# A change to a kernel

A Trainium2 kernel in Tile for eight cores. Each change is traced through the code before it is run; then its result is given, and at the end why.

## The inputs

From the reference program:

~~~python
D_MODEL = 1024
BATCH = 1
SEQ = 1024
DEPTH = 1
D_MIX = D_MODEL
D_POOL = D_MIX // 2
D_CONV = D_MIX - D_POOL
POOL_WINDOWS = (2, 4, 8, 16)
N_POOL_GROUPS = len(POOL_WINDOWS)
POOL_GROUP = D_POOL // N_POOL_GROUPS
CONV_WIDTH = 31
N_CONV_HEADS = 4
CONV_HEAD = D_CONV // N_CONV_HEADS
D_IN = D_POOL + 2 * D_CONV
N_GROUPS = 4
EXPERTS_PER_GROUP = 8
N_EXPERTS = N_GROUPS * EXPERTS_PER_GROUP
TOP_K_FINE = 2
D_EXPERT = D_MODEL // 2
MOE_BLOCK = 128
D_PLE = 256
LN_EPS = 1e-5
DN_ALPHA = (2 * DEPTH) ** 0.25
DN_BETA = (8 * DEPTH) ** -0.25
kernel_name = "hybrid_pool_conv_hmoe_deepnorm"
_drawn_inputs = setup_float32
def setup_float32(seed: int = 0) -> dict:
    key = jax.random.key(0)
    k = jax.random.split(key, 26)
    f32 = jnp.float32
    nrm = lambda kk, shape, s: jax.random.normal(kk, shape, f32) * s
    L = DEPTH
    return {
        "x": nrm(k[0], (BATCH, SEQ, D_MODEL), 1.0),
        "p": nrm(k[1], (DEPTH, BATCH, SEQ, D_PLE), 1.0),
        "w_in": nrm(k[2], (L, D_MODEL, D_IN), D_MODEL ** -0.5),
        "w_pool_mix": nrm(k[3], (L, N_POOL_GROUPS, POOL_GROUP, POOL_GROUP), POOL_GROUP ** -0.5),
        "pool_scale": 1.0 + nrm(k[4], (L, D_POOL), 0.1),
        "w_dw": nrm(k[5], (L, CONV_WIDTH, D_CONV), CONV_WIDTH ** -0.5),
        "b_dw": nrm(k[6], (L, D_CONV), 0.01),
        "conv_ln_g": 1.0 + nrm(k[7], (L, D_CONV), 0.05),
        "conv_ln_b": nrm(k[8], (L, D_CONV), 0.01),
        "w_out": nrm(k[9], (L, D_MIX, D_MODEL), D_MIX ** -0.5 * DN_BETA),
        "ln1_g": 1.0 + nrm(k[10], (L, D_MODEL), 0.05),
        "ln1_b": nrm(k[11], (L, D_MODEL), 0.01),
        "w_coarse": nrm(k[12], (L, D_MODEL, N_GROUPS), D_MODEL ** -0.5),
        "b_coarse": nrm(k[13], (L, N_GROUPS), 0.01),
        "w_fine": nrm(k[14], (L, D_MODEL, N_EXPERTS), D_MODEL ** -0.5),
        "b_fine": nrm(k[15], (L, N_EXPERTS), 0.01),
        "w_gate": nrm(k[16], (L, N_EXPERTS, D_MODEL, D_EXPERT), D_MODEL ** -0.5),
        "w_up": nrm(k[17], (L, N_EXPERTS, D_MODEL, D_EXPERT), D_MODEL ** -0.5),
        "w_down": nrm(k[18], (L, N_EXPERTS, D_EXPERT, D_MODEL), D_EXPERT ** -0.5 * DN_BETA),
        "ln2_g": 1.0 + nrm(k[19], (L, D_MODEL), 0.05),
        "ln2_b": nrm(k[20], (L, D_MODEL), 0.01),
        "w_ple_proj": nrm(k[21], (L, D_PLE, D_MODEL), D_PLE ** -0.5 * DN_BETA),
        "w_ple_gate": nrm(k[22], (L, D_MODEL, D_MODEL), D_MODEL ** -0.5),
        "ln3_g": 1.0 + nrm(k[23], (L, D_MODEL), 0.05),
        "ln3_b": nrm(k[24], (L, D_MODEL), 0.01),
    }
def setup_float32(seed=0):
    import zlib
    import numpy as np
    out = dict(_drawn_inputs(seed))
    spreads = {}
    factors = {'b_dw': 8.0,
     'conv_ln_g': 3.51,
     'conv_ln_b': 23.682,
     'ln1_b': 4.179,
     'b_coarse': 25.034,
     'b_fine': 25.139,
     'ln2_b': 6.087,
     'ln3_b': 5.698}
    for name, (base, spread) in spreads.items():
        noise = np.random.default_rng([zlib.crc32(name.encode()), seed]).standard_normal(out[name].shape)
        drawn = base * np.exp(spread * noise) if base else spread * noise
        out[name] = __import__('jax').numpy.asarray(drawn.astype(out[name].dtype))
    for name, factor in factors.items():
        out[name] = (out[name] * factor).astype(out[name].dtype)
    return out
def setup_inputs():
    return {k: jnp.asarray(v).astype(jnp.bfloat16) for k, v in setup_float32(0).items()}
~~~

## The kernel

This version passes the check below. Lines that stand in the diff are not repeated here, as marked.

~~~python
import concourse.bass as bass
import concourse.tile as tile
from concourse import mybir
BF = mybir.dt.bfloat16
F32 = mybir.dt.float32
I32 = mybir.dt.int32
U32 = mybir.dt.uint32
ACT = mybir.ActivationFunctionType
ALU = mybir.AluOpType
AX = mybir.AxisListType
ALPHA = 2.0 ** 0.25
EPS = 1e-5
NC = 8
T = 128
HALO = 30
XW = T + HALO
BLK = 16
GROUPS = [list(range(8))]
def input_shard_spec():
    return {"p": (None, None, ("core_a", "core_b", "hbm"), None)}
def kernel(tc, ins, outs):
    nc = tc.nc
    v, s, g, t = nc.vector, nc.scalar, nc.gpsimd, nc.tensor
    out = outs[0]
    sb_cm = tc.sbuf_pool(name="sb", bufs=1)
    ps_cm = tc.psum_pool(name="ps", bufs=1)
    dr_cm = None
    with sb_cm as sb, ps_cm as ps:
        def T_(shape, dt, name, tag=None, bufs=1):
            return sb.tile(shape, dt, name=name, tag=tag or name, bufs=bufs)
        def PA(shape, dt, name):
            return ps.tile(shape, dt, name=name, tag="A", bufs=4)
        def PC(name):
            return ps.tile([128, 512], F32, name=name, tag="C", bufs=4)
        sync_dep = mybir.DependencyInfo(mybir.DependencyClass.Sync, mybir.DependencyReason.DATA)
        chain = []
        def bulk(out, in_, depth=2, after=None):
            i = nc.sync.dma_start(out=out, in_=in_)
            if len(chain) >= depth:
                tc.add_manual_dep(i.ins, chain[-depth].ins.name, sync_dep, reason="bulk load depth")
            if after is not None:
                tc.add_manual_dep(i.ins, after.ins.name, sync_dep, reason="bulk load gate")
            chain.append(i)
            return i
        E = mybir.EngineType
        FIXED = {E.PE, E.DVE, E.Activation, E.Pool, E.SP}
        ms = tc.manual_schedule(engines=FIXED)
        ms.__enter__()
        w_in = ins["w_in"][0]
        win = [T_([128, 8, 512], BF, f"win{j}", tag=f"w3{j}") for j in range(3)]
        def load_win(j, h, eng=None):
            src = w_in[h * 512:(h + 1) * 512, j * 512:(j + 1) * 512].rearrange("(k p) c -> p k c", p=128)
            dst = win[j][:, 4 * h:4 * h + 4]
            if eng is not None:
                eng.dma_start(out=dst, in_=src)
            else:
                nc.sync.dma_start(out=dst, in_=src)
        wdw = T_([31, 512], BF, "wdw", tag="dw")
        nc.scalar.dma_start(out=wdw[:], in_=ins["w_dw"][0])
# ... lines 60 to 67 stand in the diff
        x2 = ins["x"][0]
        nc.sync.dma_start(out=x_sb[:], in_=x2[bass.ds(pid * T, T), :])
        hoff = (pid + 7) % 8
        nc.sync.dma_start(out=xh_sb[:], in_=x2[bass.ds(hoff * T + (T - HALO), HALO), :])
        load_win(2, 1)
        load_win(1, 0)
        load_win(1, 1)
        vec = T_([12, 128], BF, "vec")
        r = 0
        for nm in ("conv_ln_g", "conv_ln_b", "pool_scale"):
            nc.sync.dma_start(out=vec[r:r + 4, :], in_=ins[nm][0].rearrange("(r c) -> r c", c=128))
            r += 4
        load_win(0, 0)
        load_win(0, 1)
        wpm = T_([128, 4, 128], BF, "wpm")
        nc.sync.dma_start(out=wpm[:], in_=ins["w_pool_mix"][0].rearrange("g c d -> c g d"))
        wout = T_([128, 8, 1024], BF, "wout", tag="RC")
# ... lines 85 to 91 stand in the diff
                if j not in part:
                    continue
                dst = T_([128, k, 4096 // k], BF, f"e{le}{j}", tag=f"w{le}{j}")
                lst.append(dst)
                sv = ins[nm][0][bass.ds(pid + 8 * le, 1)].rearrange("o (k p) c -> p (o k) c", p=128)
# ... lines 97 to 118 stand in the diff
        ones = T_([1, 128], BF, "ones")
        v.memset(ones[:], 1.0)
        allones = T_([128, 128], BF, "allones")
        v.memset(allones[:], 1.0)
        aI = T_([128, 2, 128], BF, "aI")
        v.tensor_scalar(aI[:, 0], ident[:], ALPHA, None, ALU.mult)
        v.scalar_tensor_tensor(out=aI[:, 1], in0=ident[:], scalar=ALPHA, in1=aI[:, 0], op0=ALU.mult, op1=ALU.subtract)
        mhalf = T_([128, 1], F32, "mhalf")
        v.memset(mhalf[:], -0.5)
        dum = T_([128, 1], F32, "dum")
        s.activation(dum[:], mhalf[:], ACT.Silu)
        def warm(n):
            wz = PA([128, 4, 128], F32, "wz")
            for _ in range(n):
                t.matmul(wz[:], lhsT=ident[:], rhs=ident[:].unsqueeze(1).to_broadcast([128, 4, 128]), start=True, stop=True)
        cum = T_([128, 128], BF, "cum")
        g.memset(cum[:], 1.0)
        g.affine_select(out=cum[:], in_=cum[:], pattern=[[1, 128]], compare_op=ALU.is_gt, fill=0.0, base=0, channel_multiplier=-1)
        iot_i = T_([128, 32], I32, "iot_i")
        g.iota(iot_i[:], pattern=[[1, 32]], base=-256, channel_multiplier=0)
        tg_i = T_([128, 16], I32, "tg_i")
        g.iota(tg_i[:], pattern=[[1, 16]], base=1, channel_multiplier=0)
        invc = T_([128, 4, 128], F32, "invc", tag="sg", bufs=2)
        def rsqrt(dst, var):
            v.tensor_scalar(dst, var, EPS, None, ALU.add)
            g.tensor_tensor(dst, dst, mhalf[:], ALU.pow)
        warm(4)
        wdwT = T_([128, 4, 31], BF, "wdwT")
        pw = PA([128, 4, 32], BF, "pw")
        for m in range(4):
            t.transpose(pw[:, m, 0:31], wdw[:, m * 128:(m + 1) * 128], ident[0:31, 0:31])
        v.tensor_scalar(wdwT[:], pw[:, :, 0:31], 0.5, None, ALU.mult)
        warm(5)
        diag = [T_([128, 31, 128], BF, f"diag{m}", tag=f"RB{m}") for m in range(4)]
        def diag_pool(m, k0, k1):
            g.affine_select(out=diag[m][:, k0:k1], in_=wdwT[:, m, k0:k1].unsqueeze(2).to_broadcast([128, k1 - k0, 128]),
                            pattern=[[0, k1 - k0], [-1, 128]], compare_op=ALU.is_equal, fill=0.0, base=0, channel_multiplier=1)
        def diag_dve(m, k0, k1):
            v.tensor_tensor(diag[m][:, k0:k1], ident[:].unsqueeze(1).to_broadcast([128, k1 - k0, 128]),
# ... lines 158 to 165 stand in the diff
        v.tensor_scalar(pidf[:, 1:2], pidf[:, 0:1], 0.0, None, ALU.is_gt)
        xT = T_([128, 8, XW], BF, "xT", tag="c2")
        px = [PA([128, 4, 128], BF, "px") for _ in range(2)]
        for k in range(8):
            t.transpose(px[k // 4][:, k % 4], x_sb[:, k * 128:(k + 1) * 128], ident[:])
        v.tensor_copy(xT[:, 0:4, HALO:], px[0][:])
        s.copy(xT[:, 4:8, HALO:], px[1][:])
        pxh = PA([128, 8, 32], BF, "pxh")
        for k in range(8):
            t.transpose(pxh[:, k, 0:HALO], xh_sb[:, k * 128:(k + 1) * 128], ident[0:HALO, 0:HALO])
        v.tensor_scalar(xT[:, :, 0:HALO], pxh[:, :, 0:HALO], pidf[:, 1:2], None, ALU.mult)
        v.scalar_tensor_tensor(out=cum[:], in0=ident[:], scalar=-256.0, in1=cum[:], op0=ALU.mult, op1=ALU.add)
        iot = T_([128, 32], F32, "iot")
        v.tensor_copy(iot[:], iot_i[:])
        tg = T_([128, 16], F32, "tg")
        v.tensor_copy(tg[:], tg_i[:])
        v.tensor_scalar(pidf[:, 0:1], pidf[:, 0:1], 128.0, None, ALU.mult)
        for i, w in enumerate((2, 4, 8, 16)):
            v.tensor_scalar(invc[:, i, 0:16], tg[:], pidf[:, 0:1], float(w), ALU.add, ALU.min)
        v.reciprocal(invc[:, :, 0:16], invc[:, :, 0:16])
        diag_dve(3, 8, 16)
        tb = T_([128, 4, XW], F32, "tb", tag="d2")
        uT = T_([128, 4, XW], BF, "uT", tag="ut")
        up = T_([128, 4, XW], F32, "up", tag="e2")
        def zmm(j):
            pz = [PA([128, XW], F32, f"pz{m}") for m in range(4)]
            for h in range(2):
                for m in range(4):
                    for k in range(4 * h, 4 * h + 4):
                        t.matmul(pz[m][:], lhsT=win[j][:, k, m * 128:(m + 1) * 128], rhs=xT[:, k, :], start=(k == 0), stop=(k == 7))
            return pz
        pm = [PC("pm0"), PC("pm1")]
        for k in range(8):
            for q in range(2):
                t.matmul(pm[k // 4][:, (k % 4) * 128:(k % 4 + 1) * 128], lhsT=xT[:, k, HALO:], rhs=aI[:, q], start=(q == 0 and k % 4 == 0), stop=False)
        pz = zmm(2)
        for m in range(4):
            s.activation(tb[:, m], pz[m][:], ACT.Tanh, scale=0.5)
        pz = zmm(1)
        for m in range(4):
            v.scalar_tensor_tensor(out=uT[:, m], in0=tb[:, m], scalar=1.0, in1=pz[m][:], op0=ALU.add, op1=ALU.mult)
        diag_pool(2, 0, 31)
        diag_dve(3, 16, 31)
        pcs = {}
        st6 = T_([128, 4, 6], F32, "st6")
        mv = T_([128, 4, 2], F32, "mv")
        rs = T_([128, 4], F32, "rs")
# ... lines 213 to 219 stand in the diff
        pl = T_([128, 4, 128], F32, "pl", tag="sg", bufs=2)
        plb = T_([128, 4, 128], BF, "plb", tag="aT", bufs=2)
        def conv(m):
# ... lines 223 to 229 stand in the diff
            rsqrt(rs[:, m:m + 1], mv[:, m, 1:2])
        def head_apply(m):
            v.tensor_scalar(xh[:, m], pcs[m][:, 0:128], mv[:, m, 0:1], rs[:, m:m + 1], ALU.subtract, ALU.mult)
        def head_out(m):
            pt = PA([128, 128], BF, "pt")
            t.transpose(pt[:], xh[:, m], ident[:])
            s.activation(catT[:, 4 + m], pt[:], ACT.Silu, scale=vcol[:, m:m + 1], bias=vcol[:, 4 + m:5 + m])
        def mixmm(k, ns=(0, 1)):
            for n in ns:
                t.matmul(pm[n][:], lhsT=catT[:, k, :], rhs=wout[:, k, n * 512:(n + 1) * 512], start=False, stop=(k == 7))
        conv(0)
        pv = PA([128, 12], BF, "pv")
        t.transpose(pv[:], vec[:], ident[0:12, 0:12])
        v.tensor_copy(vcol[:], pv[:])
        pz = zmm(0)
        for m in range(4):
            s.copy(up[:, m], pz[m][:])
        head_stats(0)
        head_apply(0)
        conv(1)
        v.tensor_add(sa[:, :, 1:], up[:, :, 1:], up[:, :, :XW - 1])
        head_out(0)
        head_stats(1)
        v.tensor_add(s4[:, :, 3:], sa[:, 1:4, 3:], sa[:, 1:4, 1:XW - 2])
        head_apply(1)
        v.tensor_add(s8[:, :, 7:], s4[:, 1:3, 7:], s4[:, 1:3, 3:XW - 4])
        v.tensor_add(s16[:, :, 15:], s8[:, 1:2, 15:], s8[:, 1:2, 7:XW - 8])
        for i, src in enumerate((sa[:, 0], s4[:, 0], s8[:, 0], s16[:, 0])):
            v.tensor_mul(pl[:, i], src[:, HALO:], invc[:, i])
        v.tensor_sub(plb[:], pl[:], up[:, :, HALO:])
        conv(2)
        head_out(1)
        head_stats(2)
        head_apply(2)
        conv(3)
        pp = PA([128, 4, 128], F32, "pp")
        for i in range(4):
            t.matmul(pp[:, i], lhsT=wpm[:, i], rhs=plb[:, i], start=True, stop=True)
        head_out(2)
        v.tensor_tensor(catT[:, 0:4], pp[:], vcol[:, 8:12].unsqueeze(2).to_broadcast([128, 4, 128]), ALU.mult)
        gpk = T_([128, 8], F32, "gpk")
        g.tensor_copy(gpk[:], gbpk[:, 0])
        wrg = T_([128, 8, 36], F32, "wrg", tag="f2")
        g.tensor_tensor(wrg[:], wr[:], gpk[:].unsqueeze(2).to_broadcast([128, 8, 36]), ALU.mult)
        bbc = T_([128, 8, 128], BF, "bbc", tag="d2")
        g.tensor_copy(bbc[:], gbpk[:, 1].unsqueeze(2).to_broadcast([128, 8, 128]))
        wrh = T_([128, 2, 8, 36], BF, "wrh", tag="dw")
        mixmm(4)
        mixmm(5)
        head_stats(3)
        head_apply(3)
        for k in range(4):
            mixmm(k, (0,))
        mixmm(6, (0,))
        mixmm(0, (1,))
        head_out(3)
        v.tensor_copy(wrh[:, 0], wrg[:])
        v.tensor_tensor(wrh[:, 1], wrg[:], wrh[:, 0], ALU.subtract)
        mixmm(1, (1,))
        mixmm(2, (1,))
        mixmm(7, (0,))
# ... lines 291 to 303 stand in the diff
            for n in range(2):
                v.bn_stats(st[:, n], src[n][:])
            return finish_stats(st, mv1, tagp)
        def finish_stats(st, mv1, tagp):
            v.bn_aggr(mv1[:], st[:])
            r1 = T_([128, 2], F32, tagp + "rs")
            rsqrt(r1[:, 0:1], mv1[:, 1:2])
            v.tensor_scalar(r1[:, 1:2], mv1[:, 0:1], r1[:, 0:1], -1.0, ALU.mult, ALU.mult)
            return mv1, r1
        def ln_apply(dst, src, mv1, r1):
            v.tensor_scalar(dst[:, 0:512], src[0][:], mv1[:, 0:1], r1[:, 0:1], ALU.subtract, ALU.mult)
            s.activation(dst[:, 512:1024], src[1][:], ACT.Identity, scale=r1[:, 0:1], bias=r1[:, 1:2])
        mv1, r1 = ln_stats(pm, "l1")
        xb = T_([128, 1024], BF, "xb", tag="i2")
        ln_apply(xb, pm, mv1, r1)
        hb = []
# ... lines 320 to 326 stand in the diff
        v.tensor_copy(rbias[:], pbr[:])
# ... lines 328 to 341 stand in the diff
        v.tensor_reduce(cm[:, 0:1], L[:, 0:4], AX.X, ALU.max)
        ng = T_([128, 4], F32, "ng")
        v.tensor_scalar(ng[:], L[:, 0:4], cm[:, 0:1], -1e30, ALU.is_lt, ALU.mult)
        fm = T_([128, 4, 8], F32, "fm")
        v.tensor_tensor(fm[:], L[:, 4:36].rearrange("p (g j) -> p g j", g=4), ng[:].unsqueeze(2).to_broadcast([128, 4, 8]), ALU.add)
        fmf = fm[:].rearrange("p g j -> p (g j)")
        m8 = T_([128, 8], F32, "m8")
        v.max(m8[:], fmf)
        mask = T_([128, 32], BF, "mask")
        v.tensor_scalar(mask[:], fmf, m8[:, 1:2], None, ALU.is_ge)
        pp_ = PA([128, 32], F32, "ppos")
# ... lines 353 to 369 stand in the diff
        onehot(v, posv, 0, 1)
        s.copy(xs0[:, 0, :, 256:260], pcnt[:].rearrange("p (l S) -> p S l", S=8))
# ... lines 372 to 382 stand in the diff
                for j in range(2):
# ... lines 384 to 428 stand in the diff
            for dst, w in ((pg, wg[le]), (pu, wu[le])):
                for m in range(4):
                    for k in range(8):
                        if b == 0:
                            c = k * 32 + (le % 2) * BLK
                            rhs = xr0[:, le // 2, :, c:c + BLK]
                        else:
                            c = k * 64 + le * BLK
                            rhs = xr1[:, :, c:c + BLK]
                        t.matmul(dst[:, m], lhsT=w[:, k, m * 128:(m + 1) * 128], rhs=rhs, start=(k == 0), stop=(k == 7))
            sg = sb.tile([128, 512], F32, name="sg", tag="sg", bufs=2)
            s.activation(sg[:], pg[:].rearrange("p m c -> p (m c)"), ACT.Silu)
            aT = sb.tile([128, 4, 128], BF, name="aT", tag="aT", bufs=2)
            v.tensor_mul(aT[:].rearrange("p m c -> p (m c)"), sg[:], pu[:].rearrange("p m c -> p (m c)"))
            return aT
        def down(b, le, aT):
            u = b * 4 + le
            for n in range(2):
                py = PC("py")
                for k in range(4):
                    t.matmul(py[:], lhsT=aT[:, k], rhs=wd[le][:, k, n * 512:(n + 1) * 512], start=(k == 0), stop=(k == 3))
                if n == 0:
# ... lines 451 to 503 stand in the diff
            t.transpose(ppt[:, k], pt_sb[:, k * 128:(k + 1) * 128], ident[:])
        v.tensor_scalar(pT[:], ppt[:], 0.5, None, ALU.mult)
        ppj = [PC("ppj0"), PC("ppj1")]
# ... lines 507 to 516 stand in the diff
        warm(9)
        mv2, r2 = ln_stats(pco, "l2")
        xb2 = T_([128, 1024], BF, "xb2", tag="w02")
        ln_apply(xb2, pco, mv2, r2)
        py2 = [PA([128, 4, 128], BF, "py2") for _ in range(2)]
        for k in range(8):
            t.transpose(py2[k // 4][:, k % 4], xb2[:, k * 128:(k + 1) * 128], ident[:])
# ... lines 524 to 530 stand in the diff
                s.activation(yT[:, k], py2[1][:, k - 4], ACT.Identity, scale=sc_, bias=bi_)
        y2 = T_([128, 1024], F32, "y2", tag="w01")
        v.scalar_tensor_tensor(out=y2[:, 0:512], in0=pco[0][:], scalar=mv2[:, 0:1], in1=gb[2][:, 0:512], op0=ALU.subtract, op1=ALU.mult)
        v.scalar_tensor_tensor(out=y2[:, 0:512], in0=y2[:, 0:512], scalar=r2[:, 0:1], in1=gb[3][:, 0:512], op0=ALU.mult, op1=ALU.add)
        s.activation(y2[:, 512:], pco[1][:], ACT.Identity, scale=r2[:, 0:1], bias=r2[:, 1:2])
        g.tensor_mul(y2[:, 512:], y2[:, 512:], gb[2][:, 512:])
        g.tensor_add(y2[:, 512:], y2[:, 512:], gb[3][:, 512:])
        tg2 = T_([128, 1024], F32, "tg2", tag="w11")
        v3 = T_([128, 1024], F32, "v3", tag="w12")
        st3 = T_([128, 4, 6], F32, "st3")
        for q in range(4):
            sl = slice(q * 256, (q + 1) * 256)
            pgt = PA([128, 256], F32, "pgt")
            for k in range(8):
                t.matmul(pgt[:], lhsT=yT[:, k], rhs=wpg[k // 4][:, k % 4, sl], start=(k == 0), stop=(k == 7))
            s.activation(tg2[:, sl], pgt[:], ACT.Tanh, scale=0.5)
            v.scalar_tensor_tensor(out=tg2[:, sl], in0=tg2[:, sl], scalar=1.0, in1=ppj[q // 2][:, (q % 2) * 256:(q % 2 + 1) * 256], op0=ALU.add, op1=ALU.mult)
            v.scalar_tensor_tensor(out=v3[:, sl], in0=y2[:, sl], scalar=ALPHA, in1=tg2[:, sl], op0=ALU.mult, op1=ALU.add)
            v.bn_stats(st3[:, q], v3[:, sl])
        mv3 = T_([128, 2], F32, "mv3")
# ... lines 551 to 565 stand in the diff
~~~

## The check

Each version is built for the chip and then run in the instruction-level simulator with its race detector on. The run must end, and the outputs must be finite and agree with the reference within bounds. A version can fail by a data race, a semaphore race, a deadlock, NaN or inf, wrong values, a read of memory that it has not written, or a refusal by the build. The simulator fills memory that was never written with NaN and refuses most reads of bytes that still belong to an earlier tile. Tile gives a tile its slot at its first write; tiles of one tag take their slots in the order in which the code first writes them, while other ready work may be reordered; a deadlock over slots is found when the kernel is built.

## Change 1, to the kernel above

~~~diff
--- before.py
+++ after.py
@@ -60,8 +60,9 @@
         load_win(2, 0, nc.scalar)
         pidu = T_([128, 1], U32, "pidu")
         nc.scalar.dma_start(out=pidu[:], in_=nc.partition_id_tensor[0:1, 0:1].partition_broadcast(128))
-        rows = T_([1, 512 + 36], BF, "rows", tag="YR")
-        nc.scalar.dma_start(out=rows[:, 0:512], in_=ins["b_dw"][:, :])
+        RW = 2 * 1024
+        rows = T_([1, RW + 512 + 36], BF, "rows", tag="YR")
+        nc.scalar.dma_start(out=rows[:, RW:RW + 512], in_=ins["b_dw"][:, :])
         pid = nc.sync.partition_id()
         x_sb = T_([T, 1024], BF, "x_sb", tag="a2")
         xh_sb = T_([HALO, 1024], BF, "xh_sb", tag="b2")
@@ -85,7 +86,6 @@
         w_out = ins["w_out"][0].rearrange("(k p) c -> p k c", p=128)
         bulk(wout[:, 0:4], w_out[:, 0:4])
         bulk(wout[:, 4:8], w_out[:, 4:8])
-        gb01 = T_([128, 2, 1024], BF, "gb01", tag="V")
         wg, wu, wd = [], [], []
         def load_expert(le, after=None, part=(0, 1, 2)):
             for j, (lst, nm, k) in enumerate(((wg, "w_gate", 8), (wu, "w_up", 8), (wd, "w_down", 4))):
@@ -97,22 +97,29 @@
                 for h in range(2):
                     kk = slice(h * k // 2, (h + 1) * k // 2)
                     bulk(dst[:, kk], sv[:, kk], depth=4, after=after)
-        load_expert(0, part=(0,))
+        load_expert(0)
+        load_expert(1, part=(0, 1))
+        vec2 = T_([16, 128], BF, "vec2")
+        for i, nm in enumerate(("ln2_g", "ln2_b")):
+            nc.sync.dma_start(out=vec2[8 * i:8 * i + 8, :], in_=ins[nm][0].rearrange("(r c) -> r c", c=128))
+        pt_sb = T_([T, 256], BF, "pt_sb", tag="h5a")
+        nc.sync.dma_start(out=pt_sb[:], in_=ins["p"][0, 0])
         wr = T_([128, 8, 36], BF, "wr")
-        nc.sync.dma_start(out=wr[:, :, 0:4], in_=ins["w_coarse"][0].rearrange("(p k) c -> p k c", k=8))
-        nc.sync.dma_start(out=wr[:, :, 4:36], in_=ins["w_fine"][0].rearrange("(p k) c -> p k c", k=8))
         gbpk = T_([128, 2, 8], BF, "gbpk")
-        nc.sync.dma_start(out=gbpk[:, 0], in_=ins["ln1_g"][0].rearrange("(p k) -> p k", k=8))
-        nc.sync.dma_start(out=gbpk[:, 1], in_=ins["ln1_b"][0].rearrange("(p k) -> p k", k=8))
-        nc.sync.dma_start(out=rows[:, 512:516], in_=ins["b_coarse"][:, :])
-        nc.sync.dma_start(out=rows[:, 516:548], in_=ins["b_fine"][:, :])
-        vec2 = T_([32, 128], BF, "vec2")
-        for i, nm in enumerate(("ln1_g", "ln1_b", "ln2_g", "ln2_b")):
-            nc.sync.dma_start(out=vec2[8 * i:8 * i + 8, :], in_=ins[nm][0].rearrange("(r c) -> r c", c=128))
-        for i, nm in enumerate(("ln1_g", "ln1_b")):
-            nc.sync.dma_start(out=gb01[:, i], in_=ins[nm][0].partition_broadcast(128))
-        load_expert(0, part=(1, 2))
-        load_expert(1)
+        small = [
+            (rows[:, RW + 512:RW + 516], ins["b_coarse"][:, :]),
+            (rows[:, RW + 516:RW + 548], ins["b_fine"][:, :]),
+            (rows[:, 0:1024], ins["ln1_g"][:, :]),
+            (rows[:, 1024:2048], ins["ln1_b"][:, :]),
+            (gbpk[:, 0], ins["ln1_g"][0].rearrange("(p k) -> p k", k=8)),
+            (gbpk[:, 1], ins["ln1_b"][0].rearrange("(p k) -> p k", k=8)),
+            (wr[:, :, 0:4], ins["w_coarse"][0].rearrange("(p k) c -> p k c", k=8)),
+            (wr[:, :, 4:36], ins["w_fine"][0].rearrange("(p k) c -> p k c", k=8)),
+        ]
+        def load_small(n):
+            for o, i in small[:n]:
+                nc.gpsimd.dma_start(out=o, in_=i)
+            del small[:n]
         ident = T_([128, 128], BF, "ident")
         g.memset(ident[:], 1.0)
         g.affine_select(out=ident[:], in_=ident[:], pattern=[[-1, 128]], compare_op=ALU.is_equal, fill=0.0, base=0, channel_multiplier=1)
@@ -158,8 +165,11 @@
                             wdwT[:, m, k0:k1].unsqueeze(2).to_broadcast([128, k1 - k0, 128]), ALU.mult)
         for i, w in enumerate((2, 4, 8, 16)):
             g.memset(invc[:, i], 1.0 / w)
+        load_small(3)
         diag_pool(0, 0, 31)
+        load_small(3)
         diag_pool(1, 0, 31)
+        load_small(2)
         diag_dve(3, 0, 8)
         pidf = T_([128, 2], F32, "pidf")
         v.tensor_copy(pidf[:, 0:1], pidu[:])
@@ -213,7 +223,7 @@
         xh = T_([128, 4, 128], BF, "xh", tag="aT", bufs=2)
         catT = T_([128, 8, 128], BF, "catT", tag="i2")
         vcol = T_([128, 12], F32, "vcol")
-        vcol2 = T_([128, 32], F32, "vcol2")
+        vcol2 = T_([128, 16], F32, "vcol2")
         sa = T_([128, 4, XW], F32, "sa", tag="f2")
         sall = T_([128, 6, XW], F32, "sall", tag="B2")
         s4, s8, s16 = sall[:, 0:3], sall[:, 3:5], sall[:, 5:6]
@@ -223,7 +233,7 @@
             pcs[m] = PC("pc")
             for k in range(31):
                 t.matmul(pcs[m][:, 0:128], lhsT=uT[:, m, k:k + 128], rhs=diag[m][:, k], start=(k == 0), stop=False)
-            t.matmul(pcs[m][:, 0:128], lhsT=ones[:], rhs=rows[:, m * 128:(m + 1) * 128], start=False, stop=True)
+            t.matmul(pcs[m][:, 0:128], lhsT=ones[:], rhs=rows[:, RW + m * 128:RW + (m + 1) * 128], start=False, stop=True)
         def head_stats(m):
             v.bn_stats(st6[:, m], pcs[m][:, 0:128])
             v.bn_aggr(mv[:, m], st6[:, m])
@@ -291,13 +301,28 @@
         mixmm(3, (1,))
         mixmm(6, (1,))
         mixmm(7, (1,))
+        CW = 256 + 8
+        xs0 = T_([128, 2, 8, CW], BF, "xs0", tag="RB0")
+        xs1 = T_([128, 8, 512], BF, "xs1", tag="RB1")
+        xr0 = T_([128, 2, 8, CW], BF, "xr0", tag="RB2")
+        xr1 = T_([128, 8, 512], BF, "xr1", tag="RB3")
+        g.memset(xs0[:, :, :, 256:], 0.0)
+        cc_cm = tc.collective(replica_groups=GROUPS, shared_outs=[xr0[:], xr1[:]], sems=3, stream="d")
+        cc = cc_cm.__enter__()
         pbr = PA([128, 36], F32, "pbr")
         for k in range(8):
             t.matmul(pbr[:], lhsT=bbc[:, k], rhs=wr[:, k], start=(k == 0), stop=False)
-        t.matmul(pbr[:], lhsT=ones[:], rhs=rows[:, 512:548], start=False, stop=True)
-        pv2 = PA([128, 32], BF, "pv2")
-        t.transpose(pv2[:], vec2[:], ident[0:32, 0:32])
-        warm(8)
+        t.matmul(pbr[:], lhsT=ones[:], rhs=rows[:, RW + 512:RW + 548], start=False, stop=True)
+        gb01 = T_([128, 2, 1024], BF, "gb01", tag="V")
+        gb = [gb01[:, 0], gb01[:, 1]] + [T_([128, 1024], BF, f"gb{i}")[:] for i in range(2, 6)]
+        def gbcast(i, n):
+            pb = PA([128, 512], F32, "pb")
+            t.matmul(pb[:], lhsT=ones[:], rhs=rows[:, i * 1024 + n * 512:i * 1024 + (n + 1) * 512], start=True, stop=True)
+            s.copy(gb[i][:, n * 512:(n + 1) * 512], pb[:])
+        for n in range(2):
+            for i in range(2):
+                gbcast(i, n)
+        warm(4)
         def ln_stats(src, tagp):
             st = T_([128, 2, 6], F32, tagp + "st")
             mv1 = T_([128, 2], F32, tagp + "mv")
@@ -320,7 +345,7 @@
         for n in range(2):
             sl = slice(n * 512, (n + 1) * 512)
             ht = T_([128, 512], F32, "ht", tag="sg", bufs=2)
-            hb.append(T_([128, 512], BF, "hb", tag="aT", bufs=2))
+            hb.append(T_([128, 512], BF, f"hb{n}", tag=("ut", "dw")[n]))
             g.tensor_mul(ht[:], xb[:, sl], gb01[:, 0, sl])
             g.tensor_add(hb[n][:], ht[:], gb01[:, 1, sl])
         rbias = T_([128, 36], F32, "rbias")
@@ -328,14 +353,15 @@
         ph = [PA([128, 4, 128], BF, "ph") for _ in range(2)]
         for k in range(8):
             t.transpose(ph[k // 4][:, k % 4], xb[:, k::8], ident[:])
+        warm(1)
         hT = T_([128, 8, 128], BF, "hT", tag="d2")
         v.tensor_copy(hT[:, 0:4], ph[0][:])
         s.copy(hT[:, 4:8], ph[1][:])
-        v.tensor_copy(vcol2[:], pv2[:])
         pr = PA([128, 36], F32, "pr")
         for k in range(8):
             for q in range(2):
                 t.matmul(pr[:], lhsT=hT[:, k], rhs=wrh[:, q, k], start=(q == 0 and k == 0), stop=(q == 1 and k == 7))
+        warm(3)
         L = T_([128, 36], F32, "L")
         v.tensor_add(L[:], pr[:], rbias[:])
         cm = T_([128, 2], F32, "cm")
@@ -353,17 +379,12 @@
         t.matmul(pp_[:], lhsT=cum[:], rhs=mask[:], start=True, stop=True)
         pcnt = PA([128, 32], F32, "pcnt")
         t.matmul(pcnt[:], lhsT=allones[:], rhs=mask[:], start=True, stop=True)
+        warm(1)
         oh = T_([128, 2, 2, 8, 2, BLK], BF, "oh", tag="e2")
         posv = pp_[:].rearrange("p (h l S) -> p h S l", S=8, h=2)
         def onehot(eng, src, b, h):
             eng.tensor_tensor(oh[:, b, h], src[:, h].unsqueeze(3).to_broadcast([128, 8, 2, BLK]),
                             iot[:, b * BLK:(b + 1) * BLK].unsqueeze(1).unsqueeze(1).to_broadcast([128, 8, 2, BLK]), ALU.is_equal)
-        CW = 256 + 8
-        xs0 = T_([128, 2, 8, CW], BF, "xs0", tag="RB0")
-        xs1 = T_([128, 8, 512], BF, "xs1", tag="RB1")
-        xr0 = T_([128, 2, 8, CW], BF, "xr0", tag="RB2")
-        xr1 = T_([128, 8, 512], BF, "xr1", tag="RB3")
-        g.memset(xs0[:, :, :, 256:], 0.0)
         ys = T_([128, 8, 1024], BF, "ys", tag="RC")
         yr = T_([128, 8, 1024], BF, "yr", tag="YR")
         onehot(v, posv, 0, 0)
@@ -372,11 +393,8 @@
         pos = T_([128, 32], F32, "pos")
         s.copy(pos[:], pp_[:])
         poss = pos[:].rearrange("p (h l S) -> p h S l", S=8, h=2)
-        def send(xs_, xr_, nm):
-            with tc.collective(replica_groups=GROUPS, shared_outs=[xr_], sems=1, stream=nm) as cc:
-                inc = cc.remote_dma_broadcast_einops(xr_, xs_, remote_sem=cc.sems[0], rearrange="R P S F -> S P R F")
-                cc.wait_inc(cc.sems[0], inc, acquire=[xr_])
-                return cc.last_trigger
+        def send(i, xs_, xr_):
+            return cc.remote_dma_broadcast_einops(xr_, xs_, remote_sem=cc.sems[i], rearrange="R P S F -> S P R F")
         for h in range(2):
             for k2 in range(4):
                 pd = PA([128, 2, 8, 32], F32, "pd")
@@ -384,45 +402,12 @@
                     k = 2 * k2 + j
                     t.matmul(pd[:, j], lhsT=hb[k // 4][:, (k % 4) * 128:(k % 4 + 1) * 128], rhs=oh[:, 0, h].rearrange("p S l a -> p (S l a)"), start=True, stop=True)
                 (v.tensor_copy if k2 % 2 else s.copy)(xs0[:, h, :, k2 * 64:(k2 + 1) * 64].rearrange("p S (k c) -> p k S c", k=2), pd[:])
-            trig = send(xs0[:, h], xr0[:, h], f"d{h}")
-        load_expert(2, trig)
-        onehot(v, poss, 1, 0)
-        onehot(v, poss, 1, 1)
-        for k in range(8):
-            pd = PA([128, 2, 8, 32], F32, "pd")
-            t.matmul(pd[:], lhsT=hb[k // 4][:, (k % 4) * 128:(k % 4 + 1) * 128], rhs=oh[:, 1].rearrange("p h S l a -> p (h S l a)"), start=True, stop=True)
-            (v.tensor_copy if k % 2 else s.copy)(xs1[:, :, k * 64:(k + 1) * 64].rearrange("p S (h c) -> p h S c", h=2), pd[:])
-        trig = send(xs1[:], xr1[:], "d2")
-        load_expert(3, trig)
-        pt_sb = T_([T, 256], BF, "pt_sb", tag="h5a")
-        nc.sync.dma_start(out=pt_sb[:], in_=ins["p"][0, 0])
-        gb = [gb01[:, 0], gb01[:, 1]]
-        for i, nm in enumerate(("ln2_g", "ln2_b", "ln3_g", "ln3_b")):
-            gb.append(T_([128, 1024], BF, f"gb{i + 2}"))
-            bulk(gb[i + 2][:], ins[nm][0].partition_broadcast(128), depth=4)
-        cmx = T_([1, 4], F32, "cmx")
-        v.tensor_reduce(cmx[:], xr0[0:1, 0, :, 256:260].rearrange("p R l -> p l R"), AX.X, ALU.max)
-        cmi = T_([1, 4], I32, "cmi")
-        v.tensor_copy(cmi[:], cmx[:])
-        dd = T_([128, 2, 36], F32, "dd")
-        v.tensor_scalar(dd[:, 0, 0:4], L[:, 0:4], cm[:, 0:1], None, ALU.subtract)
-        v.tensor_scalar(dd[:, 0, 4:36], fmf, m8[:, 0:1], None, ALU.subtract)
-        s.activation(dd[:, 0], dd[:, 0], ACT.Tanh, scale=0.5)
-        v.tensor_scalar(dd[:, 1], dd[:, 0], -1.0, 1.0, ALU.mult, ALU.add)
-        v.reciprocal(dd[:, 1], dd[:, 1])
-        v.scalar_tensor_tensor(out=dd[:, 0], in0=dd[:, 0], scalar=1.0, in1=dd[:, 1], op0=ALU.add, op1=ALU.mult)
-        sc = T_([128, 4], F32, "sc")
-        v.tensor_reduce(sc[:, 0:1], dd[:, 0, 0:4], AX.X, ALU.add)
-        wm = T_([128, 32], F32, "wm")
-        v.scalar_tensor_tensor(out=wm[:], in0=dd[:, 0, 4:36], scalar=1.0, in1=mask[:], op0=ALU.mult, op1=ALU.mult, accum_out=sc[:, 1:2])
-        v.tensor_mul(sc[:, 2:3], sc[:, 0:1], sc[:, 1:2])
-        v.reciprocal(sc[:, 3:4], sc[:, 2:3])
-        v.tensor_scalar(wm[:], wm[:], sc[:, 3:4], None, ALU.mult)
-        ohw = T_([128, 8, 2, 2, 2, BLK], BF, "ohw", tag="a2")
-        wmv = wm[:].rearrange("p (h l S) -> p h S l", S=8, h=2)
-        for b in range(2):
-            for h in range(2):
-                g.tensor_tensor(ohw[:, :, b, h], oh[:, b, h], wmv[:, h].unsqueeze(3).to_broadcast([128, 8, 2, BLK]), ALU.mult)
+            inc = send(h, xs0[:, h], xr0[:, h])
+            if h == 0:
+                load_expert(1, cc.last_trigger, part=(2,))
+        for h in range(2):
+            cc.wait_inc(cc.sems[h], inc, acquire=[xr0[:, h]])
+        load_expert(2, cc.last_trigger)
         def gateup(b, le):
             pg = PA([128, 4, 128], F32, "pg")
             pu = PA([128, 4, 128], F32, "pu")
@@ -451,53 +436,113 @@
                     v.tensor_copy(ys[:, u, 0:512], py[:])
                 else:
                     s.copy(ys[:, u, 512:1024], py[:])
-        def ysend(b):
-            with tc.collective(replica_groups=GROUPS, shared_outs=[yr[:]], sems=4, stream=f"y{b}") as cc:
-                for l in range(4):
-                    u = b * 4 + l
-                    inc = cc.remote_dma_broadcast_einops(yr[u * BLK:(u + 1) * BLK], ys[:, u], remote_sem=cc.sems[l],
-                                                         rearrange="R (S a) d -> S a R d", sizes={"S": 8, "a": BLK})
-                for l in range(4):
-                    cc.wait_inc(cc.sems[l], inc, acquire=[yr[:]])
+        def ysend(u):
+            return cc.remote_dma_broadcast_einops(yr[u * BLK:(u + 1) * BLK], ys[:, u], remote_sem=cc.sems[u],
+                                                  rearrange="R (S a) d -> S a R d", sizes={"S": 8, "a": BLK})
+        def second(le):
+            with tc.If((flags // (2 ** le)) % 2 > 0):
+                down(1, le, gateup(1, le))
+        onehot(v, poss, 1, 0)
+        onehot(v, poss, 1, 1)
+        warm(7)
         aT = gateup(0, 0)
+        for k in range(8):
+            pd = PA([128, 2, 8, 32], F32, "pd")
+            t.matmul(pd[:], lhsT=hb[k // 4][:, (k % 4) * 128:(k % 4 + 1) * 128], rhs=oh[:, 1].rearrange("p h S l a -> p (h S l a)"), start=True, stop=True)
+            (v.tensor_copy if k % 2 else s.copy)(xs1[:, :, k * 64:(k + 1) * 64].rearrange("p S (h c) -> p h S c", h=2), pd[:])
+        inc = send(2, xs1[:], xr1[:])
+        cc.wait_inc(cc.sems[2], inc, acquire=[xr1[:]])
+        cc_cm.__exit__(None, None, None)
+        load_expert(3)
+        cmx = T_([1, 4], F32, "cmx")
+        v.tensor_reduce(cmx[:], xr0[0:1, 0, :, 256:260].rearrange("p R l -> p l R"), AX.X, ALU.max)
+        v.tensor_scalar(cmx[:, 0:4], cmx[:, 0:4], float(BLK), None, ALU.is_gt)
+        for l in range(1, 4):
+            v.scalar_tensor_tensor(out=cmx[:, 0:1], in0=cmx[:, l:l + 1], scalar=float(2 ** l), in1=cmx[:, 0:1], op0=ALU.mult, op1=ALU.add)
+        cmi = T_([1, 1], I32, "cmi")
+        v.tensor_copy(cmi[:], cmx[:, 0:1])
+        dd = T_([128, 2, 36], F32, "dd")
+        v.tensor_scalar(dd[:, 0, 0:4], L[:, 0:4], cm[:, 0:1], None, ALU.subtract)
+        v.tensor_scalar(dd[:, 0, 4:36], fmf, m8[:, 0:1], None, ALU.subtract)
+        s.activation(dd[:, 0], dd[:, 0], ACT.Tanh, scale=0.5)
+        v.tensor_scalar(dd[:, 1], dd[:, 0], -1.0, 1.0, ALU.mult, ALU.add)
+        v.reciprocal(dd[:, 1], dd[:, 1])
+        v.scalar_tensor_tensor(out=dd[:, 0], in0=dd[:, 0], scalar=1.0, in1=dd[:, 1], op0=ALU.add, op1=ALU.mult)
+        sc = T_([128, 4], F32, "sc")
+        v.tensor_reduce(sc[:, 0:1], dd[:, 0, 0:4], AX.X, ALU.add)
+        wm = T_([128, 32], F32, "wm")
+        v.scalar_tensor_tensor(out=wm[:], in0=dd[:, 0, 4:36], scalar=1.0, in1=mask[:], op0=ALU.mult, op1=ALU.mult, accum_out=sc[:, 1:2])
+        v.tensor_mul(sc[:, 2:3], sc[:, 0:1], sc[:, 1:2])
+        v.reciprocal(sc[:, 3:4], sc[:, 2:3])
+        v.tensor_scalar(wm[:], wm[:], sc[:, 3:4], None, ALU.mult)
+        ohw = T_([128, 8, 2, 2, 2, BLK], BF, "ohw", tag="a2")
+        wmv = wm[:].rearrange("p (h l S) -> p h S l", S=8, h=2)
+        for b in range(2):
+            for h in range(2):
+                g.tensor_tensor(ohw[:, :, b, h], oh[:, b, h], wmv[:, h].unsqueeze(3).to_broadcast([128, 8, 2, BLK]), ALU.mult)
         r1a = T_([128, 2], F32, "r1a")
         v.tensor_scalar(r1a[:], r1[:], ALPHA, None, ALU.mult)
         v1 = [T_([128, 512], F32, "v10", tag="c2"), T_([128, 512], F32, "v11", tag="f2")]
         for n in range(2):
             s.activation(v1[n][:], pm[n][:], ACT.Identity, scale=r1a[:, 0:1], bias=r1a[:, 1:2])
         WcT = T_([128, 8, 128], BF, "WcT", tag="b2")
-        prev = aT
         bhl = T_([128, 2, 1024], BF, "bhl", tag="B2")
-        for le in range(1, 4):
-            aT = gateup(0, le)
-            if le == 1:
-                pwt = PA([128, 8, 128], BF, "pwt")
-                for R in range(8):
-                    t.transpose(pwt[:, R], ohw[:, R].rearrange("p b h l a -> p (b h l a)"), ident[:])
-                v.tensor_copy(WcT[:], pwt[:])
-            down(0, le - 1, prev)
-            prev = aT
-            if le == 2:
-                for n in range(2):
-                    sl = slice(n * 512, (n + 1) * 512)
-                    g.tensor_mul(v1[n][:], v1[n][:], gb01[:, 0, sl])
-                    v.scalar_tensor_tensor(out=v1[n][:], in0=gb01[:, 1, sl], scalar=ALPHA, in1=v1[n][:], op0=ALU.mult, op1=ALU.add)
-                    s.copy(bhl[:, 0, sl], v1[n][:])
-                    g.tensor_sub(bhl[:, 1, sl], v1[n][:], bhl[:, 0, sl])
-                g.memset(ys[:, 4:8], 0.0)
-        down(0, 3, prev)
+        g.memset(ys[:, 4:8], 0.0)
+        for n in range(2):
+            g.tensor_mul(v1[n][:], v1[n][:], gb01[:, 0, n * 512:(n + 1) * 512])
+        a1 = gateup(0, 1)
+        for n in range(2):
+            sl = slice(n * 512, (n + 1) * 512)
+            v.scalar_tensor_tensor(out=v1[n][:], in0=gb01[:, 1, sl], scalar=ALPHA, in1=v1[n][:], op0=ALU.mult, op1=ALU.add)
+            s.copy(bhl[:, 0, sl], v1[n][:])
+            g.tensor_sub(bhl[:, 1, sl], v1[n][:], bhl[:, 0, sl])
+        flags = nc.values_load(cmi[0:1, 0:1], engines=(E.PE, E.DVE, E.Activation), min_val=0, max_val=15)
+        down(0, 0, aT)
+        cc_cm = tc.collective(replica_groups=GROUPS, shared_outs=[yr[:]], sems=8, stream="y")
+        cc = cc_cm.__enter__()
+        ysend(0)
+        pwt = PA([128, 8, 128], BF, "pwt")
+        for R in range(8):
+            t.transpose(pwt[:, R], ohw[:, R].rearrange("p b h l a -> p (b h l a)"), ident[:])
+        v.tensor_copy(WcT[:], pwt[:])
+        a2 = gateup(0, 2)
+        down(0, 1, a1)
+        ysend(1)
+        second(0)
+        ysend(4)
+        second(1)
+        ysend(5)
+        down(0, 2, a2)
+        ysend(2)
+        second(2)
+        ysend(6)
         wpg = [T_([128, 4, 1024], BF, f"wpg{h}", tag=f"RB{h}") for h in range(2)]
-        wpp = T_([128, 2, 1024], BF, "wpp", tag="V")
         wpgv = ins["w_ple_gate"][0].rearrange("(k p) c -> p k c", p=128)
         for h in range(2):
-            bulk(wpg[h][:], wpgv[:, 4 * h:4 * h + 4], depth=2)
-        bulk(wpp[:], ins["w_ple_proj"][0].rearrange("(k p) c -> p k c", p=128))
-        ysend(0)
-        cnts = [nc.values_load(cmi[0:1, l:l + 1], engines=(E.PE, E.DVE, E.Activation), min_val=0, max_val=128) for l in range(4)]
-        for le in range(4):
-            with tc.If(cnts[le] > BLK):
-                down(1, le, gateup(1, le))
-        ysend(1)
+            for q in range(2):
+                bulk(wpg[h][:, 2 * q:2 * q + 2], wpgv[:, 4 * h + 2 * q:4 * h + 2 * q + 2], depth=3)
+        wpp = T_([128, 2, 1024], BF, "wpp", tag="V")
+        bulk(wpp[:], ins["w_ple_proj"][0].rearrange("(k p) c -> p k c", p=128), depth=3)
+        for i, nm in enumerate(("ln2_g", "ln2_b", "ln3_g", "ln3_b")):
+            bulk(gb[i + 2], ins[nm][0].partition_broadcast(128), depth=3)
+        a3 = gateup(0, 3)
+        pv2 = PA([128, 16], BF, "pv2")
+        t.transpose(pv2[:], vec2[:], ident[0:16, 0:16])
+        v.tensor_copy(vcol2[:], pv2[:])
+        pco = [PC("pco0"), PC("pco1")]
+        for n in range(2):
+            for q in range(2):
+                t.matmul(pco[n][:], lhsT=ident[:], rhs=bhl[:, q, n * 512:(n + 1) * 512], start=(q == 0), stop=False)
+        down(0, 3, a3)
+        ysend(3)
+        second(3)
+        inc = ysend(7)
+        for u in range(8):
+            cc.wait_inc(cc.sems[u], inc, acquire=[yr[:]])
+        cc_cm.__exit__(None, None, None)
+        oa = [T_([128, 8, 512], BF, f"oa{n}", tag=f"RB{2 + n}") for n in range(2)]
+        cc_cm = tc.collective(replica_groups=GROUPS, shared_outs=[oa[0][:], oa[1][:]], sems=2, stream="o")
+        cc = cc_cm.__enter__()
         pT = T_([128, 2, 128], BF, "pT", tag="dw")
         ppt = PA([128, 2, 128], BF, "ppt")
         for k in range(2):
@@ -507,10 +552,6 @@
         for n in range(2):
             for k in range(2):
                 t.matmul(ppj[n][:], lhsT=pT[:, k], rhs=wpp[:, k, n * 512:(n + 1) * 512], start=(k == 0), stop=(k == 1))
-        pco = [PC("pco0"), PC("pco1")]
-        for n in range(2):
-            for q in range(2):
-                t.matmul(pco[n][:], lhsT=ident[:], rhs=bhl[:, q, n * 512:(n + 1) * 512], start=(q == 0), stop=False)
         for n in range(2):
             for R in range(8):
                 t.matmul(pco[n][:], lhsT=WcT[:, R], rhs=yr[:, R, n * 512:(n + 1) * 512], start=False, stop=(R == 7))
@@ -524,7 +565,7 @@
         warm(5)
         yT = T_([128, 8, 128], BF, "yT", tag="w10")
         for k in range(8):
-            sc_, bi_ = vcol2[:, 16 + k:17 + k], vcol2[:, 24 + k:25 + k]
+            sc_, bi_ = vcol2[:, k:k + 1], vcol2[:, 8 + k:9 + k]
             if k < 4:
                 v.tensor_scalar(yT[:, k], py2[0][:, k], sc_, bi_, ALU.mult, ALU.add)
             else:
@@ -551,15 +592,17 @@
         mv3, r3 = finish_stats(st3, mv3, "l3")
         x3 = T_([128, 1024], F32, "x3", tag="w20")
         ob = T_([128, 1024], BF, "ob", tag="w21")
-        C3 = 640
+        C3 = 512
         v.scalar_tensor_tensor(out=x3[:, 0:C3], in0=v3[:, 0:C3], scalar=mv3[:, 0:1], in1=gb[4][:, 0:C3], op0=ALU.subtract, op1=ALU.mult)
         v.scalar_tensor_tensor(out=ob[:, 0:C3], in0=x3[:, 0:C3], scalar=r3[:, 0:1], in1=gb[5][:, 0:C3], op0=ALU.mult, op1=ALU.add)
         s.activation(x3[:, C3:], v3[:, C3:], ACT.Identity, scale=r3[:, 0:1], bias=r3[:, 1:2])
         g.tensor_mul(x3[:, C3:], x3[:, C3:], gb[4][:, C3:])
         g.tensor_add(ob[:, C3:], x3[:, C3:], gb[5][:, C3:])
+        for n in range(2):
+            inc = cc.remote_dma_broadcast_einops(oa[n][:], ob[:, n * 512:(n + 1) * 512], remote_sem=cc.sems[n], repeat="R p f -> S p R f")
+        for n in range(2):
+            cc.wait_inc(cc.sems[n], inc, acquire=[oa[n][:]])
+        cc_cm.__exit__(None, None, None)
+        for n in range(2):
+            nc.sync.dma_start(out=out[0].rearrange("(r p) f -> p r f", p=128)[:, :, n * 512:(n + 1) * 512], in_=oa[n][:])
         ms.__exit__(None, None, None)
-        oa = T_([128, 8, 1024], BF, "oa", tag="RC")
-        with tc.collective(replica_groups=GROUPS, shared_outs=[oa[:]], sems=1, stream="o") as cc:
-            inc = cc.remote_dma_broadcast_einops(oa[:], ob[:], remote_sem=cc.sems[0], repeat="R p f -> S p R f")
-            cc.wait_inc(cc.sems[0], inc, acquire=[oa[:]])
-        nc.sync.dma_start(out=out[0].rearrange("(r p) f -> p r f", p=128), in_=oa[:])
~~~

### Trace

1. Hunks in order.
 - `rows` grows to `[1, 2596]` (tag YR), with `b_dw` at `RW`.
 - `gb01` stops being loaded by DMA.
 - Loads are reordered. `vec2` is 16 rows, `pt_sb` is early, and eight small loads go to the Pool queue in batches of 3, 3, 2.
 - `vcol2` has 16 columns. The conv bias slice shifts by `RW`.
 - The xs/xr tiles and collective "d" (3 semaphores) open before `pbr`. `gbcast` builds `gb01` by matmul, and `pv2` moves.
 - `hb0`/`hb1` move from tag aT to `ut`/`dw`. `warm` counts change.
 - The sends share one collective. Expert loads are regated, `cmx` is folded into a bit mask, and the down/`second`/`ysend` order is rewritten under collective "y" (8 semaphores).
 - `pco` moves earlier. `oa` is split over RB2/RB3 in collective "o". `C3` is 512.

2. `rows`. Columns 0:1024 come from `ln1_g`, 1024:2048 from `ln1_b`, 2048:2560 from `b_dw`, 2560:2564 from `b_coarse`, 2564:2596 from `b_fine`. Readers: `conv(0)` reads 2048:2176 and `conv(3)` reads 2432:2560; `pbr` reads 2560:2596, which is 36 wide; `gbcast(1,1)` reads 1536:2048. Batches 3+3+2 drain all eight entries, so every byte read has a writer. The row is 5192 bytes, below `yr`'s 16384 in the same tag, so YR does not grow.

3. `gbcast`. `pb` is `[128, 512]` F32, one bank; `ones` is `[1,128]` and the row slice `[1,512]`, so the contraction is one partition. The product by 1.0 is exact and `s.copy` stores bf16. ScalarE may read PSUM. Four trips write both halves of `gb01[:,0]` and `gb01[:,1]` before Pool's `g.tensor_mul(ht[:], xb[:, sl], gb01[:, 0, sl])`. Tag A holds `pbr` plus rotating `pb`; ACT frees each `pb` with no later input.

4. `vec2`. Rows 0:8 hold ln2_g and 8:16 ln2_b. The transpose uses `ident[0:16, 0:16]` into `[128,16]`. Readers take `k` and `8 + k`, last 7 and 15. `vcol2` is written just before `pco` and read for `yT` afterwards.

5. Can `hb1` in tag `dw` close a cycle? The order in `dw` is `wdw`, `wrh`, `hb1`, `pT`. The write `g.tensor_add(hb[1]...)` stands before the `pr` matmuls that read `wrh`, so Pool must hold until PE finishes `pr`. Those need `hT`, from `ph`, from `xb`; `xb` needs the LN1 `rsqrt`, which stands earlier on Pool. `rbias` needs only `pbr`. No PE, DVE or ACT instruction up to `pr` reads `hb`, `ht` or a later Pool result, and the `wz` tiles are freed by their own matmuls. Pool waits and PE proceeds: no cycle, given that order is held per engine. `hb0` in `ut` follows `uT`, whose last reader is `conv(3)`. Both sizes are 1024 bytes, below `uT`'s 1264 and `wrh`'s 1152.

6. Tag aT, 2 slots. `xh` and `plb` are finished. `aT` (0,0) lives to `down(0, 0)`; `a1` is the second. `a2` takes the slot of `aT`; `down(0, 1, a1)` frees one; `second(0)` and `second(1)` each use it while `a2` lives. After `down(0, 2, a2)` come `second(2)`, `a3`, `down(0, 3, a3)`, `second(3)`. Never more than two live. Moving `hb` out of aT keeps it from holding both slots when `gateup(0, 0)` precedes the `xs1` matmuls.

7. Tag C, 4 banks. `pm0`/`pm1` live until the `v1` activations, which precede `down(0, 0)`. Later `pco0`/`pco1` hold two while `down(0, 3)` and `second(3)` allocate `py`. Would a rotating choice pick a `pco` bank? The conv section allocates `pm0, pm1, pc` four times, with `pm` live throughout, and that needs free-slot choice; so `py` uses the two free banks. Then `ppj0`/`ppj1` make four. The open `pco` groups sit in separate banks; the Trainium skill's PSUM page limits a first matmul's clearing to its own 2 KiB bank, so the open sums survive.

8. Collective "d". xs0/xs1 take RB0/RB1 and xr0/xr1 RB2/RB3, after `diag`, whose readers are conv(0..3), all earlier. `send(0)` raises `cc.sems[0]`, `send(1)` `sems[1]`, `send(2)` `sems[2]`. The first two waits share the `inc` of `send(1)`; both sends are the same kind of broadcast, so the amounts agree. `gateup(0, 0)` reads `xr0[:, 0]` after both acquires. `xr1` is read only in `second`, after its wait. The count columns are zeroed over 256:264 of both halves, then half 0 gets `pcnt`, before the send.

9. Flags. `cmx` becomes 0/1 by `is_gt` 16, then column 0 adds 2, 4, 8 times columns 1..3; counts 20, 3, 17, 5 give 5. Bits 0 and 2 are set, so `second(0)` and `second(2)` run, matching the old tests. The largest value, 15, meets `max_val=15`. Engines in the body (PE, DVE, ACT) are the ones loaded.

10. Collective "y". `g.memset(ys[:, 4:8], 0.0)` precedes `second`, so a skipped block sends zeros. Each `ysend(u)` follows its writer: 0 after `down(0,0)`, 4 after `second(0)`, 3 after `down(0,3)`, 7 after `second(3)`. Indices 0..7 each occur once, on separate semaphores, of equal shape. `yr` replaces `rows`, whose last reader is `gbcast`. The `If` blocks now stand inside an open collective; the lines shown give no rule on that.

11. Reuse at the tail. `wpg` in RB0/RB1 follows xs0/xs1 after "d" exits; `wpp` in V follows `gb01`, whose last reader is the `v1` update. `oa` in RB2/RB3 is opened after `gateup(0, 3)`, the last reader of xr0, and `second(3)`, the last reader of xr1; it takes 8192 bytes, below xr0's 8448.

12. Expert lists. `wd` gets index 0, then 1 gated on the first trigger, then 2, 3; indices match. SP's gated loads wait on a send that needs no later SP load. `gb[2..5]` load before `y2`.

13. Output. `ob[:, 0:512]` is from DVE, the rest from Pool; each half goes to `oa[n]` on its own semaphore, is waited for, then stored to its column half.

14. Weighing: the riskiest access is the first write of `hb1` over `wrh`, closed by `pr` depending on `xb` alone. The residual risk is the `If` inside a collective. No printed line leads to a failure, so the forecast is a pass.

Verdict before the run: it passes the check (chance of passing: 77 in 100).

### Result

The version passed the check.

## Why change 1 passed

A near version deadlocked:

~~~text
concourse.bass_interp.DeadlockException: Deadlock detected!
Tile aT_843 (needed by I-844, InstTensorTensor from kernel.py::426) is waiting for a slot of tag 'aT' (without tag= or offset=, a tile's tag is its name) of pool 'sb' (bufs=2); all of that tag's slots are held by hb_665, hb_669.
If the tiles on a line above must be live at the same time, raise bufs= for their tag or give some of them another tag.
Core 0, ins I-845, InstTensorTensor from kernel.py::386 deadlocked waiting for instruction I-844, InstTensorTensor from kernel.py::426 to start in instruction I-845
[cut]
~~~

From that version to this one:

~~~diff
--- before.py
+++ after.py
@@ -346,5 +346,5 @@
             sl = slice(n * 512, (n + 1) * 512)
             ht = T_([128, 512], F32, "ht", tag="sg", bufs=2)
-            hb.append(T_([128, 512], BF, "hb", tag="aT", bufs=2))
+            hb.append(T_([128, 512], BF, f"hb{n}", tag=("ut", "dw")[n]))
             g.tensor_mul(ht[:], xb[:, sl], gb01[:, 0, sl])
             g.tensor_add(hb[n][:], ht[:], gb01[:, 1, sl])
@@ -408,4 +408,5 @@
         for h in range(2):
             cc.wait_inc(cc.sems[h], inc, acquire=[xr0[:, h]])
+        load_expert(2, cc.last_trigger)
         def gateup(b, le):
             pg = PA([128, 4, 128], F32, "pg")
@@ -442,7 +443,8 @@
             with tc.If((flags // (2 ** le)) % 2 > 0):
                 down(1, le, gateup(1, le))
-        aT = gateup(0, 0)
         onehot(v, poss, 1, 0)
         onehot(v, poss, 1, 1)
+        warm(7)
+        aT = gateup(0, 0)
         for k in range(8):
             pd = PA([128, 2, 8, 32], F32, "pd")
@@ -452,5 +454,4 @@
         cc.wait_inc(cc.sems[2], inc, acquire=[xr1[:]])
         cc_cm.__exit__(None, None, None)
-        load_expert(2, cc.last_trigger)
         load_expert(3)
         cmx = T_([1, 4], F32, "cmx")
@@ -497,12 +498,12 @@
             g.tensor_sub(bhl[:, 1, sl], v1[n][:], bhl[:, 0, sl])
         flags = nc.values_load(cmi[0:1, 0:1], engines=(E.PE, E.DVE, E.Activation), min_val=0, max_val=15)
+        down(0, 0, aT)
+        cc_cm = tc.collective(replica_groups=GROUPS, shared_outs=[yr[:]], sems=8, stream="y")
+        cc = cc_cm.__enter__()
+        ysend(0)
         pwt = PA([128, 8, 128], BF, "pwt")
         for R in range(8):
             t.transpose(pwt[:, R], ohw[:, R].rearrange("p b h l a -> p (b h l a)"), ident[:])
         v.tensor_copy(WcT[:], pwt[:])
-        down(0, 0, aT)
-        cc_cm = tc.collective(replica_groups=GROUPS, shared_outs=[yr[:]], sems=8, stream="y")
-        cc = cc_cm.__enter__()
-        ysend(0)
         a2 = gateup(0, 2)
         down(0, 1, a1)
~~~

The place most easily broken is tag `aT`, which has two slots. In the changed code `aT = gateup(0, 0)` is written before the `xs1` matmuls, and those still read `hb[k // 4]`. If both `hb` tiles sat in `aT`, they would hold both slots until those matmuls ran, while the product of `gateup(0, 0)` needs a slot first.

The near version had exactly that: `hb.append(T_([128, 512], BF, "hb", tag="aT", bufs=2))`. Its message says so: `aT_843` waits for a slot of tag `aT`, "all of that tag's slots are held by hb_665, hb_669". Its last printed line gives I-845, the `eng.tensor_tensor` of `onehot`, waiting for that product, I-844, to start: in the near version `onehot(v, poss, 1, 0)` stands behind `gateup(0, 0)` in VectorE's fixed order. The `xs1` matmuls, the last readers of `hb`, need `oh[:, 1]` from those `onehot` calls, so the cycle closes.

The diff moves both `onehot` calls ahead of `gateup(0, 0)`, which takes away the wait of I-845 behind I-844; the run does not show whether that alone would do. The line that takes the `hb` tiles out of the contested slots is `hb.append(T_([128, 512], BF, f"hb{n}", tag=("ut", "dw")[n]))`. It gives each `hb` a tag whose earlier tiles die without help from `hb`: `uT` after `conv(3)`, `wrh` after the `pr` matmuls, which depend on `xb`. The rule, that a tile gets a slot only once an earlier holder is released when all of its tag's slots are held, comes from the message. The near version's deadlock is found in building, so no program reaches a chip.

The trace in hindsight. The forecast was right. Step 6 bears on it, naming that moving `hb` out of `aT` keeps it from holding both slots when `gateup(0, 0)` precedes the `xs1` matmuls; step 5 closed the new risk in `ut` and `dw`. The counts recompute: 2596 columns, 5192 bytes, 16384 for `yr`, 1264 for `uT`, 1152 for `wrh`, 8448 for `xr0`, flag value 5. Step 7 inferred from the conv section how the pool picks a bank, and step 10 left open the `If` blocks inside an open collective; the pass settles both for the checker. Step 8's closing on the acquires fits the fact that `cc.wait_inc`, as called here, executes nothing itself and that later accesses of the acquired buffers wait for the arrivals.

To carry over. When a change moves a tile's first write ahead of the last reads of tiles in the same tag, count the live holders against `bufs`. When a tile is moved to another tag, check that the old holder's last reader does not depend on the new tile.
